# A change to a kernel

A Trainium2 kernel in Tile. Each change is traced through the code before it is run; then its result is given, and at the end why.

## The inputs

From the reference program:

~~~python
D_MODEL = 1024
BATCH = 1
SEQ = 256
DEPTH = 1
MEM_LEN = 256
POOL_WIDTH = D_MODEL // 2
POOL_WINDOWS = (2, 4, 8, 16)
POOL_GROUP = POOL_WIDTH // len(POOL_WINDOWS)
ATTN_WIDTH = D_MODEL - POOL_WIDTH
ATTN_HEAD_DIM = 64
ATTN_HEADS = ATTN_WIDTH // ATTN_HEAD_DIM
IN_WIDTH = POOL_WIDTH + 3 * ATTN_WIDTH
MOBA_BLOCK = 256
MOBA_TOPK = 3
Q_CHUNK = 16
XATTN_HEADS = 4
XATTN_HEAD_DIM = D_MODEL // XATTN_HEADS
D_FF = -(-8 * D_MODEL // (3 * 256)) * 256
DEEPNORM_ALPHA = (2.0 * DEPTH) ** 0.25
DEEPNORM_BETA = (8.0 * DEPTH) ** -0.25
LN_EPS = 1e-5
kernel_name = "hymba_pool_moba_deepnorm_layer"
_drawn_inputs = setup_inputs
def setup_inputs(seed: int = 0) -> dict:
    key = jax.random.key(seed)
    ks = jax.random.split(key, 20)
    f32 = jnp.float32
    nrm = lambda k, shape, s: jax.random.normal(k, shape, f32) * s
    L, D = DEPTH, D_MODEL
    return {
        "x": nrm(ks[0], (BATCH, SEQ, D), 1.0),
        "mem": nrm(ks[1], (BATCH, MEM_LEN, D), 1.0),
        "w_in": nrm(ks[2], (L, D, IN_WIDTH), D ** -0.5),
        "w_pool": nrm(ks[3], (L, len(POOL_WINDOWS), POOL_GROUP, POOL_GROUP), POOL_GROUP ** -0.5),
        "pool_scale": 1.0 + nrm(ks[4], (L, POOL_WIDTH), 0.02),
        "w_out": nrm(ks[5], (L, D, D), D ** -0.5 * DEEPNORM_BETA),
        "ln1_g": 1.0 + nrm(ks[6], (L, D), 0.02),
        "ln1_b": nrm(ks[7], (L, D), 0.02),
        "w_xq": nrm(ks[8], (L, D, D), D ** -0.5),
        "w_xkv": nrm(ks[9], (L, D, 2 * D), D ** -0.5),
        "w_xo": nrm(ks[10], (L, D, D), D ** -0.5 * DEEPNORM_BETA),
        "ln2_g": 1.0 + nrm(ks[11], (L, D), 0.02),
        "ln2_b": nrm(ks[12], (L, D), 0.02),
        "w_gate": nrm(ks[13], (L, D, D_FF), D ** -0.5),
        "w_up": nrm(ks[14], (L, D, D_FF), D ** -0.5),
        "w_down": nrm(ks[15], (L, D_FF, D), D_FF ** -0.5 * DEEPNORM_BETA),
        "ln3_g": 1.0 + nrm(ks[16], (L, D), 0.02),
        "ln3_b": nrm(ks[17], (L, D), 0.02),
    }
def setup_inputs(seed=0):
    import zlib
    import numpy as np
    out = dict(_drawn_inputs(seed))
    spreads = {}
    factors = {'pool_scale': 8.0,
     'ln1_b': 2.761,
     'ln2_g': 2.728,
     'ln2_b': 2.769,
     'ln3_g': 2.861,
     'ln3_b': 2.874}
    for name, (base, spread) in spreads.items():
        noise = np.random.default_rng([zlib.crc32(name.encode()), seed]).standard_normal(out[name].shape)
        drawn = base * np.exp(spread * noise) if base else spread * noise
        out[name] = __import__('jax').numpy.asarray(drawn.astype(out[name].dtype))
    for name, factor in factors.items():
        out[name] = (out[name] * factor).astype(out[name].dtype)
    return out
~~~

## The kernel

This version passes the check below. Lines that stand in the diff are not repeated here, as marked.

~~~python
from contextlib import ExitStack
import concourse.bass as bass
import concourse.tile as tile
from concourse import mybir
from concourse.masks import make_identity
from concourse._compat import with_exitstack
F32 = mybir.dt.float32
F32R = mybir.dt.float32r
AF = mybir.ActivationFunctionType
OP = mybir.AluOpType
AX = mybir.AxisListType
P = 128
D = 1024
S = 256
# ... lines 15 to 21 stand in the diff
FB = DFF // P
NFC = DFF // CW
WINDOWS = (2, 4, 8, 16)
PADW = 16
# ... lines 26 to 35 stand in the diff
    ln1_g, ln1_b, w_xq, w_xkv, w_xo, ln2_g, ln2_b, w_gate, w_up, w_down, ln3_g, ln3_b, out,
):
    nc = tc.nc
    cp = ctx.enter_context(tc.tile_pool(name="const", bufs=1))
    wp = ctx.enter_context(tc.tile_pool(name="weights", bufs=W_BUFS))
    ap = ctx.enter_context(tc.tile_pool(name="acts", bufs=A8_BUFS))
# ... lines 42 to 56 stand in the diff
    nc.gpsimd.memset(tri, 0.0)
    nc.gpsimd.affine_select(
        out=tri[:, P:], in_=tri[:, P:], compare_op=OP.is_ge, fill=NEG, base=0,
        pattern=[[-1, P]], channel_multiplier=1,
    )
# ... lines 62 to 154 stand in the diff
        pss = [bank(f"ps{j}").rearrange("p (h s) -> p h s", h=2) for j in range(2)]
        for h in range(2):
            for j in range(2):
                hs = slice(j * HD, (j + 1) * HD)
# ... lines 159 to 173 stand in the diff
            q0, q1 = probs[hp // 2, 0, j][:, hp % 2], probs[hp // 2, 1, j][:, hp % 2]
            nc.tensor.transpose(p0[:, j, :P], q0[:, :P], ident)
            nc.tensor.transpose(p0[:, j, P:], q1[:, :P], ident)
            nc.tensor.transpose(p1[:, j, :], q1[:, P:], ident)
        s0 = sp.tile([P, 2, S], F32, name="s0", bufs=2)
# ... lines 179 to 305 stand in the diff
            for kk in range(2):
# ... lines 307 to 402 stand in the diff
    import numpy as np
    import concourse.bacc as bacc
    from concourse.bass_utils import run_bass_kernel_spmd
    nc = bacc.Bacc("TRN2", target_bir_lowering=False, num_devices=1)
    arrays, args = {}, []
    for name in _INS:
        a = np.ascontiguousarray(inputs[name])
        a = a.reshape(a.shape[1:])
        arrays[f"in_{name}"] = a
        args.append(nc.dram_tensor(f"in_{name}", a.shape, mybir.dt.from_np(a.dtype), kind="ExternalInput").ap())
    args.append(nc.dram_tensor("out_0", (S, D), F32, kind="ExternalOutput").ap())
    with tile.TileContext(nc) as tc:
        decoder_layer(tc, *args)
    r = run_bass_kernel_spmd(nc, [arrays], core_ids=[0])
    return r.results[0]["out_0"].reshape(1, S, D)
~~~

## The check

Each version is built for the chip and then run in the instruction-level simulator with its race detector on. The run must end, and the outputs must be finite and agree with the reference within bounds. A version can fail by a data race, a semaphore race, a deadlock, NaN or inf, wrong values, a read of memory that it has not written, or a refusal by the build. The simulator fills memory that was never written with NaN and refuses most reads of bytes that still belong to an earlier tile. Tile gives a tile its slot at its first write; tiles of one tag take their slots in the order in which the code first writes them, while other ready work may be reordered; a deadlock over slots is found when the kernel is built.

## Change 1, to the kernel above

~~~diff
--- before.py
+++ after.py
@@ -15,7 +15,6 @@
 T = S // P
 KD = D // P
 CW = 256
-HEADS = 8
 HD = 64
 XH = 4
 DFF = 2816
@@ -26,10 +25,47 @@
 ALPHA = 2.0 ** 0.25
 EPS = 1e-5
 NEG = -3.0e38
-RAW_BUFS, W_BUFS = 5, 8
+RAW_BUFS, W_BUFS, AHEAD = 5, 8, 6
 A8_BUFS = 9
-LAST_T = 3
 PR_BUFS = 6
+def r32(t):
+    return t.bitcast(F32)
+class Stream:
+    def __init__(self, nc, pool):
+        self.nc, self.pool = nc, pool
+        self.src, self.tiles, self.notes = [], [], {}
+        self.used = 0
+    def add(self, src, parts=2):
+        n = src.shape[1] // parts
+        first = len(self.src)
+        self.src += [src[:, i * n:(i + 1) * n, :] for i in range(parts)]
+        return range(first, len(self.src))
+    def before(self, number, load):
+        self.notes.setdefault(number, []).append(load)
+    def prepare(self, upto):
+        nc = self.nc
+        while len(self.tiles) < min(upto, len(self.src)):
+            i = len(self.tiles)
+            for load in self.notes.pop(i, []):
+                load()
+            src = self.src[i]
+            raw = self.pool.tile(list(src.shape), F32, tag="raw", name=f"w{i}r", bufs=RAW_BUFS)
+            nc.sync.dma_start(raw, src)
+            hi = self.pool.tile(list(src.shape), F32R, tag="hi", name=f"w{i}h")
+            lo = self.pool.tile(list(src.shape), F32R, tag="lo", name=f"w{i}l")
+            nc.scalar.copy(hi, raw)
+            nc.vector.tensor_sub(lo, raw, r32(hi))
+            self.tiles.append((hi, lo))
+    def get(self, numbers, k):
+        n = self.src[numbers[0]].shape[1]
+        self.prepare(numbers[k // n] + 1)
+        hi, lo = self.tiles[numbers[k // n]]
+        return hi[:, k % n, :], lo[:, k % n, :]
+    def done(self, numbers, k):
+        n = self.src[numbers[0]].shape[1]
+        if k % n == n - 1:
+            self.used += 1
+            self.prepare(self.used + AHEAD)
 @with_exitstack
 def decoder_layer(
     ctx: ExitStack, tc: tile.TileContext, x, mem, w_in, w_pool, pool_scale, w_out,
@@ -42,15 +78,60 @@
     sp = ctx.enter_context(tc.tile_pool(name="small", bufs=3))
     pa = ctx.enter_context(tc.tile_pool(name="pacc", bufs=4, space=bass.MemoryType.PSUM))
     pb = ctx.enter_context(tc.tile_pool(name="pmisc", bufs=4, space=bass.MemoryType.PSUM))
+    ctx.enter_context(tc.manual_schedule())
     def a8(name, dt=F32):
         return ap.tile([P, KD, S], dt, tag="a8", name=name)
     def bank(name):
         return pb.tile([P, 512], F32, tag="b", name=name)
-    def r32(t):
-        return t.bitcast(F32)
+    def accbank(name):
+        return pa.tile([P, 512], F32, tag="acc", name=name)
+    ws = Stream(nc, wp)
+    def cols(w, c0, parts=2):
+        return ws.add(w[:, c0:c0 + CW].rearrange("(k p) n -> p k n", p=P), parts)
+    def rows(w, k0, c0):
+        return ws.add(w[k0 * P:(k0 + 2) * P, c0:c0 + D].rearrange("(k p) n -> p k n", p=P))
+    c_q = [cols(w_in, 512, 4), cols(w_in, 768)]
+    c_k = [cols(w_in, 1024 + c * CW) for c in range(2)]
+    c_v = [cols(w_in, 1536 + c * CW) for c in range(2)]
+    c_u = [cols(w_in, c * CW) for c in range(2)]
+    c_xk = [cols(w_xkv, c * CW) for c in range(4)]
+    c_mix = [rows(w_out, k, 0) for k in range(0, KD, 2)]
+    c_xv = [rows(w_xkv, k, D) for k in range(0, KD, 2)]
+    c_xq = [cols(w_xq, c * CW) for c in range(4)]
+    c_xo = [rows(w_xo, k, 0) for k in range(0, KD, 2)]
+    c_gu = [(cols(w_gate, c * CW), cols(w_up, c * CW)) for c in range(NFC)]
+    c_dn = [rows(w_down, k, 0) for k in range(0, FB, 2)]
     xt = ap.tile([P, T, D], F32, tag="a8", name="xt")
-    for t in range(T):
-        nc.sync.dma_start(xt[:, t, :], x[t * P:(t + 1) * P, :])
+    mt = ap.tile([P, T, D], F32, tag="a8", name="mt")
+    def load_x(c):
+        nc.sync.dma_start(xt[:, :, c * CW:(c + 1) * CW],
+                          x[:, c * CW:(c + 1) * CW].rearrange("(t p) d -> p t d", p=P))
+    def load_mem():
+        nc.sync.dma_start(mt, mem.rearrange("(t p) d -> p t d", p=P))
+    wpl = cp.tile([P, 4, P], F32, name="wpl")
+    psc = cp.tile([P, 4], F32, name="psc")
+    def load_pool():
+        nc.sync.dma_start(wpl, w_pool.rearrange("g c d -> c g d"))
+        with nc.allow_non_contiguous_dma(reason="512 scales"):
+            nc.sync.dma_start(psc, pool_scale.rearrange("(g d) -> d g", g=4))
+    gb = {}
+    def load_gb(i, g, b):
+        def load():
+            gb[i] = []
+            for v, tag in ((g, "g"), (b, "b")):
+                t = cp.tile([P, D], F32, tag=tag, name=f"{tag}{i}")
+                nc.sync.dma_start(t, v[None, :].to_broadcast([P, D]))
+                gb[i].append(t)
+        return load
+    load_x(0)
+    ws.before(c_q[0][1], lambda: load_x(1))
+    ws.before(c_q[0][2], lambda: load_x(2))
+    ws.before(c_q[0][3], lambda: load_x(3))
+    ws.before(c_v[1][0], load_mem)
+    ws.before(c_u[1][0], load_pool)
+    ws.before(c_mix[0][0], load_gb(1, ln1_g, ln1_b))
+    ws.before(c_xo[0][0], load_gb(2, ln2_g, ln2_b))
+    ws.before(c_dn[2][0], load_gb(3, ln3_g, ln3_b))
     ident = cp.tile([P, P], F32, name="ident")
     make_identity(nc, ident)
     tri = cp.tile([P, S], F32, name="tri")
@@ -62,93 +143,105 @@
     cnt = cp.tile([P, PADW], F32, name="cnt")
     nc.gpsimd.iota(cnt, pattern=[[1, PADW]], base=1, channel_multiplier=0,
                    allow_small_or_imprecise_dtypes=True)
-    fac = cp.tile([P, 4, PADW], F32, name="fac")
-    for g, w in enumerate(WINDOWS):
-        nc.vector.tensor_scalar(fac[:, g, :], cnt, float(w), 1.0 / w, op0=OP.min, op1=OP.mult)
-    nc.vector.reciprocal(fac, fac)
     mhalf = cp.tile([P, 1], F32, name="mhalf")
     nc.gpsimd.memset(mhalf, -0.5)
     upad = cp.tile([P, 4, PADW + S], F32, name="upad")
     nc.gpsimd.memset(upad[:, :, :PADW], 0.0)
-    def split(src, shape, name):
-        n = shape[1] // 2
-        his, los = [], []
-        for i in range(2):
-            sh = [shape[0], n, shape[2]]
-            raw = wp.tile(sh, F32, tag="raw", name=name + "_r", bufs=RAW_BUFS)
-            nc.sync.dma_start(raw, src[:, i * n:(i + 1) * n, :])
-            hi = wp.tile(sh, F32R, tag="hi", name=name + "_h")
-            lo = wp.tile(sh, F32R, tag="lo", name=name + "_l")
-            nc.scalar.copy(hi, raw)
-            nc.vector.tensor_sub(lo, raw, r32(hi))
-            his.append(hi)
-            los.append(lo)
-        return his, los
-    def at(parts, k):
-        n = parts[0].shape[1]
-        return parts[k // n][:, k % n, :]
-    def cols(w, c0, name):
-        return split(w[:, c0:c0 + CW].rearrange("(k p) n -> p k n", p=P), [P, KD, CW], name)
-    def rows(w, k0, c0, name):
-        return split(w[k0 * P:(k0 + 2) * P, c0:c0 + D].rearrange("(k p) n -> p k n", p=P),
-                     [P, 2, D], name)
-    def three(ps, wa, wb, xa, xb, start, stop):
-        nc.tensor.matmul(ps, wa, xa, start=start, stop=False)
-        nc.tensor.matmul(ps, wa, xb, start=False, stop=False)
-        nc.tensor.matmul(ps, wb, xa, start=False, stop=stop)
-    def proj_t(ps, w, f, xT):
-        (wh, wl), (xh, xl) = w, xT
-        s = slice(f * P, (f + 1) * P)
+    fac = cp.tile([P, 4, PADW], F32, name="fac")
+    def three(ps, w, y, start, stop):
+        (wa, wb), (ya, yb) = w, y
+        nc.tensor.matmul(ps, wa, ya, start=start, stop=False)
+        nc.tensor.matmul(ps, wa, yb, start=False, stop=False)
+        nc.tensor.matmul(ps, wb, ya, start=False, stop=stop)
+    def pair(hl, *ix):
+        return hl[0][ix], hl[1][ix]
+    ALL = slice(None)
+    def proj_t(pss, numbers, yT, last=True):
+        for f in range(2):
+            for k in range(KD):
+                hi, lo = ws.get(numbers, k)
+                s = slice(f * P, (f + 1) * P)
+                three(pss[f], (hi[:, s], lo[:, s]), pair(yT, ALL, k), k == 0, k == KD - 1)
+                if f == 1 and last:
+                    ws.done(numbers, k)
+                yield
+    def proj_n(ps, numbers, yT, t, last=True):
         for k in range(KD):
-            three(ps, at(wh, k)[:, s], at(wl, k)[:, s], xh[:, k, :], xl[:, k, :], k == 0, k == KD - 1)
-    def proj_n(accs, chunks, xT, ts, first, last):
-        xh, xl = xT
+            three(ps, pair(yT, ALL, k, slice(t * P, (t + 1) * P)), ws.get(numbers, k), k == 0, k == KD - 1)
+            if last:
+                ws.done(numbers, k)
+            yield
+    def proj_rows(acc, chunks, get, ts, ns, first, last, free):
         nk = 2 * len(chunks)
-        for c, (k0, (wh, wl)) in enumerate(chunks):
+        for c, (k0, numbers) in enumerate(chunks):
             for t in ts:
-                tsl = slice(t * P, (t + 1) * P)
                 for j in range(2):
-                    for n in range(2):
-                        ns = slice(n * 512, (n + 1) * 512)
-                        k = k0 + j
-                        i = 2 * c + j
-                        three(accs[t][n], xh[:, k, tsl], xl[:, k, tsl], at(wh, j)[:, ns], at(wl, j)[:, ns],
-                              first and i == 0, last and i == nk - 1)
-    def transposed(dst, tok, t, name):
-        h, l = dst
+                    i = 2 * c + j
+                    y = pair(get(k0 + j), ALL, slice(t * P, (t + 1) * P))
+                    hi, lo = ws.get(numbers, j)
+                    for n in ns:
+                        s = slice(n * 512, (n + 1) * 512)
+                        three(acc[t][n], y, (hi[:, s], lo[:, s]), first and i == 0, last and i == nk - 1)
+                    if free and t == ts[-1]:
+                        ws.done(numbers, j)
+                    yield
+    def run(gen, n=None):
+        while n is None or n > 0:
+            if next(gen, gen) is gen:
+                return False
+            n = None if n is None else n - 1
+        return True
+    def split(h, l, ps, scale=None):
+        nc.scalar.copy(h, ps)
+        nc.vector.tensor_sub(l, ps, r32(h))
+    def transpose_tok(dst, tok, t, k0):
+        ps = bank("tp")
+        for k in range(4):
+            nc.tensor.transpose(ps[:, k * P:(k + 1) * P], tok[:, (k0 + k) * P:(k0 + k + 1) * P], ident)
         ts = slice(t * P, (t + 1) * P)
-        for k0 in range(0, KD, 4):
-            ps = bank(name)
-            for k in range(4):
-                nc.tensor.transpose(ps[:, k * P:(k + 1) * P], tok[:, (k0 + k) * P:(k0 + k + 1) * P], ident)
-            v = ps.rearrange("p (k t) -> p k t", k=4)
-            nc.scalar.copy(h[:, k0:k0 + 4, ts], v)
-            nc.vector.tensor_sub(l[:, k0:k0 + 4, ts], v, r32(h[:, k0:k0 + 4, ts]))
+        split(dst[0][:, k0:k0 + 4, ts], dst[1][:, k0:k0 + 4, ts], ps.rearrange("p (k t) -> p k t", k=4))
     xT = (a8("xTh", F32R), a8("xTl", F32R))
-    for t in range(T):
-        transposed(xT, xt[:, t, :], t, "xtp")
     qkT = a8("qkT")
     qT, kT = qkT[:, 0:4, :], qkT[:, 4:8, :]
-    vt = cp.tile([P, T, 512], F32, name="vt")
-    for dst, c0, sc in ((qT, 512, HD ** -0.5), (kT, 1024, 1.0)):
-        for c in range(2):
-            w = cols(w_in, c0 + c * CW, "wqk")
-            ps = bank("pqk").rearrange("p (f t) -> p f t", f=2)
+    pss = [accbank(f"pq{f}")[:, :S] for f in range(2)]
+    for c in range(4):
+        ws.prepare(c + 1)
+        ps = bank("tx").rearrange("p (k t) -> p k t", k=2)
+        for k in range(2):
+            for t in range(T):
+                nc.tensor.transpose(ps[:, k, t * P:(t + 1) * P],
+                                    xt[:, t, (2 * c + k) * P:(2 * c + k + 1) * P], ident)
+        split(xT[0][:, 2 * c:2 * c + 2, :], xT[1][:, 2 * c:2 * c + 2, :], ps)
+        for k in range(2 * c, 2 * c + 2):
+            hi, lo = ws.get(c_q[0], k)
             for f in range(2):
-                proj_t(ps[:, f, :], w, f, xT)
-            nc.scalar.mul(dst[:, 2 * c:2 * c + 2, :], ps, sc)
-    def softmax(pt, nh, name):
-        mx = sp.tile([P, 4], F32, name="mx")
-        nc.vector.tensor_reduce(mx[:, :nh], pt, op=OP.max, axis=AX.X, negate=True)
-        return mx
-    def exps(dst, src, mx, nh):
-        sm = sp.tile([P, 4], F32, name="sm")
-        for j in range(nh):
+                s = slice(f * P, (f + 1) * P)
+                three(pss[f], (hi[:, s], lo[:, s]), pair(xT, ALL, k), k == 0, k == KD - 1)
+            ws.done(c_q[0], k)
+    for f in range(2):
+        nc.scalar.mul(qT[:, f, :], pss[f], HD ** -0.5)
+    for dst, numbers, sc in ((qT[:, 2:4, :], c_q[1], HD ** -0.5), (kT[:, 0:2, :], c_k[0], 1.0),
+                             (kT[:, 2:4, :], c_k[1], 1.0)):
+        ps = accbank("pqk").rearrange("p (f t) -> p f t", f=2)
+        run(proj_t([ps[:, f, :] for f in range(2)], numbers, xT))
+        nc.scalar.mul(dst, ps, sc)
+    for g, w in enumerate(WINDOWS):
+        nc.vector.tensor_scalar(fac[:, g, :], cnt, float(w), 1.0 / w, op0=OP.min, op1=OP.mult)
+    nc.vector.reciprocal(fac, fac)
+    def exps(dst, src, mx):
+        sm = sp.tile([P, 2], F32, name="sm", bufs=6)
+        for j in range(2):
             nc.scalar.activation(dst[:, j, :], src[:, j, :], AF.Exp, bias=mx[:, j:j + 1], scale=1.0,
                                  accum_out=sm[:, j:j + 1])
-        nc.vector.reciprocal(sm[:, :nh], sm[:, :nh])
-        for j in range(nh):
+        return sm
+    def scaled(dst, sm):
+        nc.vector.reciprocal(sm, sm)
+        for j in range(2):
             nc.vector.tensor_scalar(dst[:, j, :], dst[:, j, :], sm[:, j:j + 1], None, op0=OP.mult)
+    def negmax(src):
+        mx = sp.tile([P, 2], F32, name="mx", bufs=6)
+        nc.vector.tensor_reduce(mx, src, op=OP.max, axis=AX.X, negate=True)
+        return mx
     probs = {}
     def scores(hq, t):
         w = (t + 1) * P
@@ -159,15 +252,18 @@
                 hp = 2 * hq + h
                 nc.tensor.matmul(pss[j][:, h, :w], qT[hs, hp, t * P:(t + 1) * P], kT[hs, hp, :w],
                                  start=True, stop=True)
+        todo = []
         for j in range(2):
-            pr = sp.tile([P, 2, S], F32, name="pr", bufs=PR_BUFS)
-            nc.vector.tensor_add(pr[:, :, :w], pss[j][:, :, :w],
-                                 tri[:, None, S - w:].to_broadcast([P, 2, w]))
-            mx = softmax(pr[:, :, :w], 2, "a")
-            exps(pr[:, :, :w], pr[:, :, :w], mx, 2)
+            pr = sp.tile([P, 2, S], F32, name="pr", bufs=PR_BUFS)[:, :, :w]
+            nc.vector.tensor_add(pr, pss[j][:, :, :w], tri[:, None, S - w:].to_broadcast([P, 2, w]))
+            mx = negmax(pr)
+            todo.append((pr, exps(pr, pr, mx)))
             probs[hq, t, j] = pr
+        for pr, sm in todo:
+            scaled(pr, sm)
     cT = (a8("cTh", F32R), a8("cTl", F32R))
-    def attend(hp):
+    pts = {}
+    def probs_t(hp):
         p0 = bank("pt0").rearrange("p (j t) -> p j t", j=2)
         p1 = bank("pt1")[:, :S].rearrange("p (j t) -> p j t", j=2)
         for j in range(2):
@@ -179,127 +275,163 @@
         s1 = sp.tile([P, 2, P], F32, name="s1", bufs=2)
         nc.vector.tensor_copy(s0, p0)
         nc.scalar.copy(s1, p1)
+        pts[hp] = s0, s1
+    vt = cp.tile([P, T, 512], F32, name="vt")
+    def attend(hp):
+        s0, s1 = pts[hp]
         po = bank("po")
         for j in range(2):
             hs = slice(j * HD, (j + 1) * HD)
             vs = slice((2 * hp + j) * HD, (2 * hp + j + 1) * HD)
             nc.tensor.matmul(po[hs, :S], vt[:, 0, vs], s0[:, j, :], start=True, stop=False)
             nc.tensor.matmul(po[hs, P:S], vt[:, 1, vs], s1[:, j, :], start=False, stop=True)
-        nc.scalar.copy(cT[0][:, 4 + hp, :], po[:, :S])
-        nc.vector.tensor_sub(cT[1][:, 4 + hp, :], po[:, :S], r32(cT[0][:, 4 + hp, :]))
-    for c in range(2):
-        w = cols(w_in, 1536 + c * CW, "wv")
-        ps = bank("pv").rearrange("p (t n) -> p t n", t=2)
-        for t in range(T):
-            ts = slice(t * P, (t + 1) * P)
-            for k in range(KD):
-                three(ps[:, t, :], xT[0][:, k, ts], xT[1][:, k, ts], at(w[0], k), at(w[1], k),
-                      k == 0, k == KD - 1)
-        nc.scalar.copy(vt[:, :, c * CW:(c + 1) * CW], ps)
-    for hq in range(2):
-        for t in range(T):
-            scores(hq, t)
-        for h in range(2):
-            attend(2 * hq + h)
-    wpl = cp.tile([P, 4, P], F32, name="wpl")
-    nc.sync.dma_start(wpl, w_pool.rearrange("g c d -> c g d"))
-    psc = cp.tile([P, 4], F32, name="psc")
-    with nc.allow_non_contiguous_dma(reason="512 scales"):
-        nc.sync.dma_start(psc, pool_scale.rearrange("(g d) -> d g", g=4))
-    def pool_group(g):
+        split(cT[0][:, 4 + hp, :], cT[1][:, 4 + hp, :], po[:, :S])
+    pooled = {}
+    def windows(g):
         w = WINDOWS[g]
         cur, n = upad[:, g, :], 1
         while n < w:
-            nxt = sp.tile([P, PADW + S], F32, name="win", bufs=4)
+            nxt = sp.tile([P, PADW + S], F32, name="win", bufs=3)
             nc.vector.tensor_add(nxt[:, 2 * n - 1:], cur[:, 2 * n - 1:], cur[:, n - 1:PADW + S - n])
             cur, n = nxt, 2 * n
         nc.vector.tensor_mul(cur[:, PADW:2 * PADW], cur[:, PADW:2 * PADW], fac[:, g, :])
-        pl = sp.tile([P, S], F32, tag="win", name="pl", bufs=4)
-        nc.vector.scalar_tensor_tensor(pl, cur[:, PADW:], 1.0 / w, upad[:, g, PADW:],
+        pl = upad[:, g, PADW:]
+        nc.vector.scalar_tensor_tensor(pl, cur[:, PADW:], 1.0 / w, pl,
                                        op0=OP.mult, op1=OP.subtract)
+        pooled[g] = pl
+    def mix_pool(g):
         pm = bank("pm")
-        nc.tensor.matmul(pm[:, :S], wpl[:, g, :], pl, start=True, stop=True)
+        nc.tensor.matmul(pm[:, :S], wpl[:, g, :], pooled[g], start=True, stop=True)
         nc.scalar.activation(cT[0][:, g, :], pm[:, :S], AF.Copy, bias=0.0, scale=psc[:, g:g + 1])
         nc.vector.scalar_tensor_tensor(cT[1][:, g, :], pm[:, :S], psc[:, g:g + 1],
                                        r32(cT[0][:, g, :]), op0=OP.mult, op1=OP.subtract)
-    for c in range(2):
-        w = cols(w_in, c * CW, "wu")
-        ps = bank("pu").rearrange("p (f t) -> p f t", f=2)
-        for f in range(2):
-            proj_t(ps[:, f, :], w, f, xT)
-        nc.scalar.copy(upad[:, 2 * c:2 * c + 2, PADW:], ps)
-        for f in range(2):
-            pool_group(2 * c + f)
-    mt = ap.tile([P, T, D], F32, tag="a8", name="mt")
+    def do_v():
+        for c in range(2):
+            ps = accbank("pv").rearrange("p (t n) -> p t n", t=2)
+            for t in range(T):
+                yield from proj_n(ps[:, t, :], c_v[c], xT, t, t == T - 1)
+            nc.scalar.copy(vt[:, :, c * CW:(c + 1) * CW], ps)
+    def do_u():
+        for c in range(2):
+            ps = accbank("pu").rearrange("p (f t) -> p f t", f=2)
+            yield from proj_t([ps[:, f, :] for f in range(2)], c_u[c], xT)
+            nc.scalar.copy(upad[:, 2 * c:2 * c + 2, PADW:], ps)
+            for f in range(2):
+                windows(2 * c + f)
+    mT = (a8("mTh", F32R), a8("mTl", F32R))
+    xkT = a8("xkT")
+    def do_xk():
+        for c in range(4):
+            ps = accbank("pxk").rearrange("p (f t) -> p f t", f=2)
+            yield from proj_t([ps[:, f, :] for f in range(2)], c_xk[c], mT)
+            nc.scalar.copy(xkT[:, 2 * c:2 * c + 2, :], ps)
+    v, u, xk = do_v(), do_u(), do_xk()
+    scores(0, 0)
+    run(v, 4)
+    scores(0, 1)
+    run(v)
+    probs_t(0)
+    run(u, 4)
+    probs_t(1)
+    run(u, 4)
+    scores(1, 0)
+    attend(0)
+    run(u, 4)
+    scores(1, 1)
+    attend(1)
+    run(u)
     for t in range(T):
-        nc.sync.dma_start(mt[:, t, :], mem[t * P:(t + 1) * P, :])
-    mT = (a8("mTh", F32R), a8("mTl", F32R))
+        transpose_tok(mT, mt[:, t, :], t, 0)
     for t in range(T):
-        transposed(mT, mt[:, t, :], t, "mtp")
-    xkT = a8("xkT")
-    for c in range(4):
-        w = cols(w_xkv, c * CW, "wxk")
-        ps = bank("pxk").rearrange("p (f t) -> p f t", f=2)
-        for f in range(2):
-            proj_t(ps[:, f, :], w, f, mT)
-        nc.scalar.copy(xkT[:, 2 * c:2 * c + 2, :], ps)
-    def bcast(v, name, tag):
-        t = cp.tile([P, D], F32, tag=tag, name=name)
-        nc.sync.dma_start(t, v[None, :].to_broadcast([P, D]))
-        return t
-    def norm(dst, tok, acc, g, b, after=None):
-        r = sp.tile([P, D], F32, name="r", bufs=2)
-        dst = r if dst is None else dst
-        st = sp.tile([P, 2, 6], F32, name="st")
-        for n in range(2):
+        transpose_tok(mT, mt[:, t, :], t, 4)
+    run(xk, 4)
+    probs_t(2)
+    mix_pool(0)
+    run(xk, 6)
+    probs_t(3)
+    mix_pool(1)
+    run(xk, 6)
+    attend(2)
+    run(xk, 6)
+    attend(3)
+    mix_pool(2)
+    run(xk, 10)
+    mix_pool(3)
+    run(xk)
+    class Norm:
+        def __init__(self, i, tok, acc, dst=None):
+            self.i, self.tok, self.acc = i, tok, acc
+            self.r = sp.tile([P, D], F32, name="r", bufs=2)
+            self.dst = self.r if dst is None else dst
+            self.st = sp.tile([P, 2, 6], F32, name="st")
+        def add(self, n):
             ns = slice(n * 512, (n + 1) * 512)
-            nc.vector.scalar_tensor_tensor(r[:, ns], tok[:, ns], ALPHA, acc[n], op0=OP.mult, op1=OP.add)
-            nc.vector.bn_stats(st[:, n, :], r[:, ns])
-        mv = sp.tile([P, 2], F32, name="mv")
-        nc.vector.bn_aggr(mv, st)
-        rs = sp.tile([P, 1], F32, name="rs")
-        nc.vector.tensor_scalar(rs, mv[:, 1:2], EPS, None, op0=OP.add)
-        nc.gpsimd.tensor_tensor(rs, rs, mhalf, op=OP.pow)
-        for n in range(2):
+            nc.vector.scalar_tensor_tensor(self.r[:, ns], self.tok[:, ns], ALPHA, self.acc[n],
+                                           op0=OP.mult, op1=OP.add)
+            nc.vector.bn_stats(self.st[:, n, :], self.r[:, ns])
+        def stats(self):
+            self.mv = sp.tile([P, 2], F32, name="mv")
+            nc.vector.bn_aggr(self.mv, self.st)
+            self.rs = sp.tile([P, 1], F32, name="rs")
+            nc.vector.tensor_scalar(self.rs, self.mv[:, 1:2], EPS, None, op0=OP.add)
+            nc.gpsimd.tensor_tensor(self.rs, self.rs, mhalf, op=OP.pow)
+        def scale(self, n):
             ns = slice(n * 512, (n + 1) * 512)
-            nc.vector.scalar_tensor_tensor(r[:, ns], r[:, ns], mv[:, 0:1], g[:, ns],
+            g, b = gb[self.i]
+            nc.vector.scalar_tensor_tensor(self.r[:, ns], self.r[:, ns], self.mv[:, 0:1], g[:, ns],
                                            op0=OP.subtract, op1=OP.mult)
-            nc.vector.scalar_tensor_tensor(dst[:, ns], r[:, ns], rs, b[:, ns],
+            nc.vector.scalar_tensor_tensor(self.dst[:, ns], self.r[:, ns], self.rs, b[:, ns],
                                            op0=OP.mult, op1=OP.add)
-            if after is not None:
-                after(r, ns)
-    def accs(name):
-        return [[pa.tile([P, 512], F32, tag="acc", name=f"{name}{t}{n}") for n in range(2)] for t in range(T)]
-    def natural(w, c0, nk, xT, name, tail):
-        acc = accs(name)
-        chunks = [(k, rows(w, k, c0, "w" + name)) for k in range(0, nk, 2)] if tail is None else None
-        return acc, chunks
-    def project(w, c0, nk, xT, name, tail):
-        acc = accs(name)
-        ks = list(range(0, nk, 2))
-        head, rest = ks[:len(ks) - tail], ks[len(ks) - tail:]
-        for i, k in enumerate(head):
-            proj_n(acc, [(k, rows(w, k, c0, "w" + name))], xT, range(T), i == 0, not rest and i == len(head) - 1)
-        held = [(k, rows(w, k, c0, "w" + name)) for k in rest]
+    def project(chunks, get, held, norms):
+        acc = [[accbank(f"acc{t}{n}") for n in range(2)] for t in range(T)]
+        numbered = [(2 * i, c) for i, c in enumerate(chunks)]
+        head, rest = numbered[:len(chunks) - held], numbered[len(chunks) - held:]
+        if head:
+            yield from proj_rows(acc, head, get, range(T), range(2), True, False, True)
         for t in range(T):
-            if held:
-                proj_n(acc, held, xT, [t], not head, True)
-        return acc
-    g1, b1 = bcast(ln1_g, "g1", "g"), bcast(ln1_b, "b1", "b")
-    acc = project(w_out, 0, KD, cT, "mix", 2)
+            norm = norms(t, acc[t])
+            for n in range(2):
+                yield from proj_rows(acc, rest, get, [t], [n], not head, True, t == T - 1 and n == 1)
+                norm.add(n)
+            norm.stats()
+            yield norm
+    def normed(gen):
+        for got in gen:
+            if got is not None:
+                return got
     h1 = ap.tile([P, T, D], F32, tag="a8", name="h1")
+    mix = project(c_mix, lambda k: (cT[0][:, k], cT[1][:, k]), 2,
+                  lambda t, acc: Norm(1, xt[:, t, :], acc, h1[:, t, :]))
+    n0 = normed(mix)
+    for n in range(2):
+        n0.scale(n)
+    n1 = normed(mix)
+    run(mix)
+    for n in range(2):
+        n1.scale(n)
     h1T = (a8("h1Th", F32R), a8("h1Tl", F32R))
+    xv = ap.tile([P, T, D], F32, tag="a8", name="xv")
+    def do_xv():
+        acc = [[accbank(f"xv{t}{n}") for n in range(2)] for t in range(T)]
+        yield from proj_rows(acc, [(2 * i, c) for i, c in enumerate(c_xv)], lambda k: (mT[0][:, k], mT[1][:, k]),
+                             range(T), range(2), True, True, True)
+        for t in range(T):
+            for n in range(2):
+                nc.scalar.copy(xv[:, t, n * 512:(n + 1) * 512], acc[t][n])
+    gv = do_xv()
+    run(gv, 8)
     for t in range(T):
-        norm(h1[:, t, :], xt[:, t, :], acc[t], g1, b1)
-        transposed(h1T, h1[:, t, :], t, "h1tp")
-    xv = ap.tile([P, T, D], F32, tag="a8", name="xv")
-    acc = project(w_xkv, D, KD, mT, "xv", 0)
-    for t in range(T):
-        for n in range(2):
-            nc.scalar.copy(xv[:, t, n * 512:(n + 1) * 512], acc[t][n])
+        for k0 in (0, 4):
+            transpose_tok(h1T, h1[:, t, :], t, k0)
+            run(gv, 2)
+    run(gv)
     xqT = a8("xqT")
     oT = (a8("oTh", F32R), a8("oTl", F32R))
-    xpr = {}
+    xpr, xpt = {}, {}
+    def do_xq(h):
+        ps = accbank("pxq").rearrange("p (f t) -> p f t", f=2)
+        yield from proj_t([ps[:, f, :] for f in range(2)], c_xq[h], h1T)
+        nc.scalar.mul(xqT[:, 2 * h:2 * h + 2, :], ps, 256 ** -0.5)
     def xscores(h):
         ps = bank("xs").rearrange("p (t s) -> p t s", t=2)
         for t in range(T):
@@ -307,96 +439,102 @@
                 nc.tensor.matmul(ps[:, t, :], xqT[:, 2 * h + kk, t * P:(t + 1) * P], xkT[:, 2 * h + kk, :],
                                  start=kk == 0, stop=kk == 1)
         pr = sp.tile([P, 2, S], F32, name="xpr", tag="pr", bufs=PR_BUFS)
-        mx = softmax(ps, 2, "x")
-        exps(pr, ps, mx, 2)
+        scaled(pr, exps(pr, ps, negmax(ps)))
         xpr[h] = pr
-    def xattend(h):
+    def xprobs_t(h):
         pp = bank("xpt").rearrange("p (s t) -> p s t", s=2)
         for s in range(2):
             for t in range(T):
                 nc.tensor.transpose(pp[:, s, t * P:(t + 1) * P], xpr[h][:, t, s * P:(s + 1) * P], ident)
         st = sp.tile([P, 2, S], F32, name="xst", tag="s0", bufs=2)
         nc.vector.tensor_copy(st, pp)
+        xpt[h] = st
+    def xattend(h):
         po = bank("xo").rearrange("p (d t) -> p d t", d=2)
         for dd in range(2):
             for s in range(2):
                 c = h * 256 + dd * P
-                nc.tensor.matmul(po[:, dd, :], xv[:, s, c:c + P], st[:, s, :], start=s == 0, stop=s == 1)
-        nc.scalar.copy(oT[0][:, 2 * h:2 * h + 2, :], po)
-        nc.vector.tensor_sub(oT[1][:, 2 * h:2 * h + 2, :], po, r32(oT[0][:, 2 * h:2 * h + 2, :]))
-    for h in range(XH):
-        w = cols(w_xq, h * CW, "wxq")
-        ps = bank("pxq").rearrange("p (f t) -> p f t", f=2)
-        for f in range(2):
-            proj_t(ps[:, f, :], w, f, h1T)
-        nc.scalar.mul(xqT[:, 2 * h:2 * h + 2, :], ps, 256 ** -0.5)
-        xscores(h)
-        if h:
-            xattend(h - 1)
-    xattend(XH - 1)
-    g2, b2 = bcast(ln2_g, "g2", "g"), bcast(ln2_b, "b2", "b")
-    acc = project(w_xo, 0, KD, oT, "xo", LAST_T)
+                nc.tensor.matmul(po[:, dd, :], xv[:, s, c:c + P], xpt[h][:, s, :], start=s == 0, stop=s == 1)
+        split(oT[0][:, 2 * h:2 * h + 2, :], oT[1][:, 2 * h:2 * h + 2, :], po)
+    xq = [do_xq(h) for h in range(XH)]
+    run(xq[0])
+    run(xq[1], 4)
+    xscores(0)
+    run(xq[1])
+    run(xq[2], 4)
+    xscores(1)
+    run(xq[2], 6)
+    xprobs_t(0)
+    run(xq[2])
+    run(xq[3], 4)
+    xscores(2)
+    xattend(0)
+    run(xq[3], 6)
+    xprobs_t(1)
+    run(xq[3])
     h2 = ap.tile([P, T, D], F32, tag="a8", name="h2")
+    xo = project(c_xo, lambda k: (oT[0][:, k], oT[1][:, k]), 2,
+                 lambda t, acc: Norm(2, h1[:, t, :], acc, h2[:, t, :]))
+    xattend(1)
+    xprobs_t(2)
+    run(xo, 3)
+    xscores(3)
+    xattend(2)
+    run(xo, 5)
+    xprobs_t(3)
+    xattend(3)
     h2T = (a8("h2Th", F32R), a8("h2Tl", F32R))
-    for t in range(T):
-        norm(h2[:, t, :], h1[:, t, :], acc[t], g2, b2)
-        transposed(h2T, h2[:, t, :], t, "h2tp")
     gT = [(a8(f"gTh{i}", F32R), a8(f"gTl{i}", F32R)) for i in range(3)]
-    def gslot(f):
-        return gT[f // KD][0][:, f % KD], gT[f // KD][1][:, f % KD]
-    wg, wu = cols(w_gate, 0, "wg"), cols(w_up, 0, "wu")
-    for t in range(T):
-        ts = slice(t * P, (t + 1) * P)
-        ps = bank("pgn")
-        for i, w in enumerate((wg, wu)):
-            for k in range(KD):
-                three(ps[:, i * CW:(i + 1) * CW], h2T[0][:, k, ts], h2T[1][:, k, ts], at(w[0], k), at(w[1], k),
-                      k == 0, k == KD - 1)
-        sg = sp.tile([P, 512], F32, tag="pr", name="sg", bufs=PR_BUFS)
-        nc.scalar.activation(sg[:, :CW], ps[:, :CW], AF.Silu, bias=0.0, scale=1.0)
-        nc.vector.tensor_mul(sg[:, :CW], sg[:, :CW], ps[:, CW:])
+    n0 = normed(xo)
+    for n in range(2):
+        n0.scale(n)
+    n1 = normed(xo)
+    run(xo)
+    for k0 in (0, 4):
+        transpose_tok(h2T, h2[:, 0, :], 0, k0)
+    def first_gu(t):
+        ps = accbank("pgn")
+        for i, numbers in enumerate(c_gu[0]):
+            yield from proj_n(ps[:, i * CW:(i + 1) * CW], numbers, h2T, t, t == T - 1)
+        sg = sp.tile([P, 512], F32, tag="pr", name="sg", bufs=PR_BUFS)[:, :CW]
+        nc.scalar.activation(sg, ps[:, :CW], AF.Silu, bias=0.0, scale=1.0)
+        nc.vector.tensor_mul(sg, sg, ps[:, CW:])
+        yield sg
+    def first_gu_t(t, sg):
         pt = bank("pgt")
         for f in range(2):
             nc.tensor.transpose(pt[:, f * P:(f + 1) * P], sg[:, f * P:(f + 1) * P], ident)
-        v = pt[:, :CW].rearrange("p (f t) -> p f t", f=2)
-        nc.scalar.copy(gT[0][0][:, 0:2, ts], v)
-        nc.vector.tensor_sub(gT[0][1][:, 0:2, ts], v, r32(gT[0][0][:, 0:2, ts]))
+        ts = slice(t * P, (t + 1) * P)
+        split(gT[0][0][:, 0:2, ts], gT[0][1][:, 0:2, ts], pt[:, :CW].rearrange("p (f t) -> p f t", f=2))
+    for n in range(2):
+        n1.scale(n)
+    sg0 = normed(first_gu(0))
+    for k0 in (0, 4):
+        transpose_tok(h2T, h2[:, 1, :], 1, k0)
+    gu1 = first_gu(1)
+    run(gu1, 4)
+    first_gu_t(0, sg0)
+    sg1 = normed(gu1)
     for c in range(1, NFC):
-        wg, wu = cols(w_gate, c * CW, "wg"), cols(w_up, c * CW, "wu")
-        pg = bank("pg").rearrange("p (f t) -> p f t", f=2)
+        pg = accbank("pg").rearrange("p (f t) -> p f t", f=2)
         pu = bank("pu").rearrange("p (f t) -> p f t", f=2)
-        for f in range(2):
-            proj_t(pg[:, f, :], wg, f, h2T)
-        for f in range(2):
-            proj_t(pu[:, f, :], wu, f, h2T)
+        run(proj_t([pg[:, f, :] for f in range(2)], c_gu[c][0], h2T))
+        if c == 1:
+            first_gu_t(1, sg1)
+        run(proj_t([pu[:, f, :] for f in range(2)], c_gu[c][1], h2T))
         sg = sp.tile([P, 2, S], F32, name="sgt", tag="pr", bufs=PR_BUFS)
         nc.scalar.activation(sg, pg, AF.Silu, bias=0.0, scale=1.0)
         nc.vector.tensor_mul(sg, sg, pu)
         i, f = divmod(2 * c, KD)
-        nc.scalar.copy(gT[i][0][:, f:f + 2, :], sg)
-        nc.vector.tensor_sub(gT[i][1][:, f:f + 2, :], sg, r32(gT[i][0][:, f:f + 2, :]))
-    g3, b3 = bcast(ln3_g, "g3", "g"), bcast(ln3_b, "b3", "b")
-    acc = accs("dn")
-    ks = list(range(0, FB, 2))
-    def down(chunks, ts, first, last):
-        for c, (k0, (wh, wl)) in enumerate(chunks):
-            for t in ts:
-                tsl = slice(t * P, (t + 1) * P)
-                for j in range(2):
-                    gh, gl = gslot(k0 + j)
-                    for n in range(2):
-                        ns = slice(n * 512, (n + 1) * 512)
-                        i = 2 * c + j
-                        three(acc[t][n], gh[:, tsl], gl[:, tsl], at(wh, j)[:, ns], at(wl, j)[:, ns],
-                              first and i == 0, last and i == 2 * len(chunks) - 1)
-    for k in ks[:-LAST_T]:
-        down([(k, rows(w_down, k, 0, "wd"))], range(T), k == 0, False)
-    held = [(k, rows(w_down, k, 0, "wd")) for k in ks[-LAST_T:]]
+        split(gT[i][0][:, f:f + 2, :], gT[i][1][:, f:f + 2, :], sg)
+    dn = project(c_dn, lambda k: (gT[k // KD][0][:, k % KD], gT[k // KD][1][:, k % KD]), 3,
+                 lambda t, acc: Norm(3, h2[:, t, :], acc))
     for t in range(T):
-        down(held, [t], False, True)
-        def store(r, ns, t=t):
-            nc.sync.dma_start(out[t * P:(t + 1) * P, ns], r[:, ns])
-        norm(None, h2[:, t, :], acc[t], g3, b3, store)
+        norm = normed(dn)
+        for n in range(2):
+            norm.scale(n)
+            nc.sync.dma_start(out[t * P:(t + 1) * P, n * 512:(n + 1) * 512], norm.r[:, n * 512:(n + 1) * 512])
+    run(dn)
 _INS = ["x", "mem", "w_in", "w_pool", "pool_scale", "w_out", "ln1_g", "ln1_b", "w_xq", "w_xkv", "w_xo",
         "ln2_g", "ln2_b", "w_gate", "w_up", "w_down", "ln3_g", "ln3_b"]
 def kernel(**inputs):
~~~

### Trace

1. Hunks in order.
- Constants: `HEADS` and `LAST_T` go; `AHEAD = 6` arrives.
- `Stream`: tags `raw` (5), `hi` and `lo` (8 each), filled by number and look-ahead.
- `tc.manual_schedule()`, `accbank` (tag `acc`, 4 banks), column and row chunk lists, and loads attached to stream numbers (`xt`, `mt`, `wpl`, `psc`, tags `g` and `b`).
- `fac` moves later; the projections become generators.
- The query part is fused with the x transposes, on two `acc` banks.
- `mx`/`sm` become [P,2] with 6 buffers; `attend` is divided into `probs_t` and `attend`; `win` drops to 3; `pl` is now in place in `upad`.

2. Does the stream count its parts rightly? `c_q[0]` has 4 parts of n=2: numbers 0-3. `c_q[1]` is 4-5, `c_k` 6-9, `c_v` 10-13, `c_u` 14-17, `c_xk` 18-25. `c_mix`, `c_xv`, `c_xq` and `c_xo` take 8 each: 26-57. `c_gu` is 11×4: 58-101; `c_dn` is 11×2: 102-123. The other column parts have n=4, so `k % n == n - 1` fires at k=3 and 7. Row parts have n=1 and fire at each j. Each part is counted once: `proj_t` only with `f == 1`, `proj_n` only with `last`, `proj_rows` only with `free and t == ts[-1]`.

3. Can a `hi` slot be wanted before its old tile is used? Tile i is made by `done` once `used >= i - 5`; it takes the slot of i-8. Consumption follows stream order: v, u, xk, mix, xv, xq, xo, gu, dn, each exhausted before the next one's `done`. Thus i-8 has all its matmuls written earlier. First trip: `used`=1 prepares to 7, and tiles 0-6 need seven slots. Middle: first gate/up holds 58-61 over t=0, with `used`=58 and 64 tiles made. Last: dn holds three chunks, 118-123, with `used`=118, and 118+6=124 covers all six. `get` therefore never outruns eight slots. Raw has five, freed by the copy and subtraction directly after its DMA. No cycle.

4. Are the attached loads ahead of their readers, and behind the old readers of their slots? `load_x(c)` precedes stream part c, and `ws.prepare(c + 1)` precedes the transposes of columns 256c to 256c+255. Each pass reads only its own 256 columns. `load_mem` sits at 12 and `load_pool` at 16; both are emitted before u ends, while `mt` and `wpl` are read after `run(u)`. `load_gb(2)` is at 50, made at `used`=45, inside xq; both `n.scale` calls for layer 1 are before `gv`. `load_gb(3)` is at 106, made at `used`=101, after layer 2's scaling. Tags `g` and `b` with one slot hold.

5. Tag `a8`, nine slots, in first-write order: xt, xTh, xTl, qkT, mt, cTh, cTl, mTh, mTl make nine. xkT is tenth; xT's last reader is `run(u)` and qkT's is `scores(1, 1)`, both earlier. h1 reuses one of the rest. At h1T: mT(2), xkT, h1, h1T(2), then xv makes seven; xqT after `run(gv)`, with mT gone, and oT(2) give eight. h2 is written in `n0.scale` after xq[3], so h1T is free. Later h2, h2T(2) and gT(6) make nine; oT, xv, xkT and h1 are finished by `run(xo)`, before the first gT write. Closed.

6. Does an interleaving read something unwritten? xq steps: `xscores(0)` follows `run(xq[0])`; `xscores(2)` comes four steps into xq[3], after `run(xq[2])`. xo head is 2 chunks × 2 t × 2 j = 8 steps. Chunk 0 reads oT k 0,1 (head 0); chunk 1 reads k 2,3, written by `xattend(1)` before `run(xo, 3)`. 3+5=8 stops exactly at the eighth yield; the held part reads k 4-7 after `xattend(3)`. gv has 16 steps: 8+4×2=16, and the final `run(gv)` makes the xv copies before `xattend(0)`. Mix reads cT 0-7: attends give 4-7 and `mix_pool(0..3)` give 0-3, all earlier. `first_gu(0)` reads h2T rows for t=0 only, and those are transposed first; t=1 is transposed before `gu1`.

7. PSUM groups. The Trainium skill's PSUM page says a `first_mm` clears bits over the whole bank and the quadrants written, so two open groups that both use it cannot share a bank and quadrant. In the fused query loop f alternates per k, but `pss` are two separate `accbank`s. Elsewhere `proj_t` finishes f=0 over eight k before f=1 starts in the same bank; `proj_n` likewise for t, and for i in `pgn`. `proj_rows` has one bank per (t, n). Held calls pass `first = not head`, False, and last i = nk-1, so the sum is neither restarted nor left open. Four `acc` banks: mix's are read by `norm.add` before gv writes; xv's are copied before xq; xo's are read before `pgn`. Tag `b` lives only inside each helper, and `tx` and `pu` inside a loop trip.

8. Small tags. `pr`, six: scores(0,0), (0,1), (1,0) fill six; (1,1) needs the first two, read by `probs_t(0)` and `probs_t(1)` earlier. Later users hold at most a few. `s0`, two: at most pts 0,1, both attended before `probs_t(2)`; xst alternates with `xattend`. `r`, two: n0 is scaled before n1 begins. `win`, three: w=16 makes four, where the fourth reads the third and takes the first's slot, already read by the second. Written starts 1, 3, 7, 15 meet read starts 1, 3, 7. Closed.

9. `pl` in place: out and in1 are the same `upad` elements, in1 read elementwise. `windows` has finished reading raw u for g by then, and groups do not overlap. Inputs share start partition 0, so the Vector engine page's quadrant warning does not bite. `mix_pool` reads `pooled[g]` after `run(u)`. Its left-over zeros in the pad are untouched.

10. Operands: `three(ps, w, y)` computes wa·ya + wa·yb + wb·ya, and both argument orders (weights first in `proj_t`, activations first in `proj_n`) match the stationary need. `Norm.add` has one PSUM input, and in `stats` GpSimd touches only SBUF `rs` and `mhalf`. `negmax` yields [P,2] for two heads. `normed` returns the first non-None, the norm or `sg`; bare yields give None. `run` compares with the generator itself, so yielded objects do not end it.

11. Space, per partition: a8 73,728; weights 20,480+65,536; const ident 512, tri 1,024, cnt 64, fac 256, mhalf 4, upad 4,352, vt 4,096, wpl 2,048, psc 16, g/b 8,192, or 20,564; small pr 12,288, s0 4,096, s1 2,048, win 3,264, r 8,192, others 276, or 30,164. The sum is 210,472 against about 212,800 usable. Padding of the tiny tiles to 32 bytes adds several hundred bytes. Relative to before, `win` saves 1,088 and `mx`/`sm` grow at most 192.

12. Queues under code order: every wait found is on an instruction written earlier, so in-order queues cannot form a cycle. What `manual_schedule` checks remains a residual doubt.

13. Weighing: no fault followed to a failure. The riskiest access is the reuse of `hi`/`lo` slots by look-ahead, closed by `self.prepare(self.used + AHEAD)` with 6 below 8 and consumption in stream order. The forecast is a pass.

Verdict before the run: it passes the check (chance of passing: 86 in 100).

### Result

The version passed the check.

## Why change 1 passed

A near version deadlocked:

~~~text
DeadlockException: Deadlock detected!
Tile w25r_990 (needed by I-991, InstDMACopy from kernel.py::53) is waiting for a slot of tag 'raw' of pool 'weights' (bufs=5); all of that tag's slots are held by w20r_720, w21r_750, w22r_820, w23r_838, w24r_972.
Tile pr_664 (needed by I-665, InstTensorTensor from kernel.py::258) is waiting for a slot of tag 'pr' (without tag= or offset=, a tile's tag is its name) of pool 'small' (bufs=6); all of that tag's slots are held by pr_447, pr_454, pr_486, pr_493, pr_625, pr_632.
[cut]
~~~

From that version to this one:

~~~diff
--- before.py
+++ after.py
@@ -292,10 +292,10 @@
         cur, n = upad[:, g, :], 1
         while n < w:
-            nxt = sp.tile([P, PADW + S], F32, name="win", bufs=4)
+            nxt = sp.tile([P, PADW + S], F32, name="win", bufs=3)
             nc.vector.tensor_add(nxt[:, 2 * n - 1:], cur[:, 2 * n - 1:], cur[:, n - 1:PADW + S - n])
             cur, n = nxt, 2 * n
         nc.vector.tensor_mul(cur[:, PADW:2 * PADW], cur[:, PADW:2 * PADW], fac[:, g, :])
-        pl = sp.tile([P, S], F32, tag="win", name="pl", bufs=4)
-        nc.vector.scalar_tensor_tensor(pl, cur[:, PADW:], 1.0 / w, upad[:, g, PADW:],
+        pl = upad[:, g, PADW:]
+        nc.vector.scalar_tensor_tensor(pl, cur[:, PADW:], 1.0 / w, pl,
                                        op0=OP.mult, op1=OP.subtract)
         pooled[g] = pl
@@ -331,29 +331,30 @@
     scores(0, 1)
     run(v)
-    scores(1, 0)
-    run(u, 4)
-    scores(1, 1)
-    run(u, 4)
     probs_t(0)
     run(u, 4)
     probs_t(1)
     run(u, 4)
+    scores(1, 0)
     attend(0)
     run(u, 4)
+    scores(1, 1)
     attend(1)
     run(u)
-    probs_t(2)
     for t in range(T):
         transpose_tok(mT, mt[:, t, :], t, 0)
-    probs_t(3)
     for t in range(T):
         transpose_tok(mT, mt[:, t, :], t, 4)
+    run(xk, 4)
+    probs_t(2)
+    mix_pool(0)
+    run(xk, 6)
+    probs_t(3)
+    mix_pool(1)
+    run(xk, 6)
     attend(2)
+    run(xk, 6)
     attend(3)
-    mix_pool(0)
-    run(xk, 16)
-    mix_pool(1)
-    run(xk, 16)
     mix_pool(2)
+    run(xk, 10)
     mix_pool(3)
     run(xk)
~~~

The easiest break was tag `pr`: six slots, eight score tiles. `scores(0, 0)`, `scores(0, 1)` and `scores(1, 0)` take six; `scores(1, 1)` needs two back. All four hq=0 tiles are read by both `probs_t(0)` and `probs_t(1)`, because each takes one `hp % 2` half. Here both are written before `scores(1, 1)`, so its slots are free by an earlier instruction.

The near version wrote `scores(1, 0)` and `scores(1, 1)` before `probs_t(0)`. Its message says that `pr_664`, needed by I-665, waits while six `pr` tiles hold every slot. Under `tc.manual_schedule()` the written order evidently stood, and the release lay behind the waiting write. The `raw` wait on `w25r_990` is likely a consequence: the `tensor_sub` readers of `w20r_720` to `w24r_972` stand behind I-665 on Vector.

A second trap, not in the part of the message that is shown and not run alone: four `pl` tiles shared four `win` slots and lived until `mix_pool`, all after `run(u)`. Three would hold slots when group 3 needs two live windows. `pl = upad[:, g, PADW:]` removes it.

The rule, a slot is released only after its old tile's last access (here a read), which under `tc.manual_schedule()` should be written before the new write when all of that tag's slots are held, comes from the message and the code order.

On a chip. No chip run of this version is shown, and a pass in the simulator leaves that open.

The trace in hindsight. The forecast was right. Step 8 decided it: six `pr` tiles filled, and `scores(1, 1)` placed after `probs_t(0)` and `probs_t(1)`; its `win` count also holds, since the fourth window takes the first's slot after the second has read it. The recount agrees: stream numbers 0 to 123, 118+6=124, eight xo head steps, sixteen gv steps, and 210,472 bytes before padding. The result settles the doubt in step 12 about `manual_schedule` for this order, and the space margin in step 11.

To carry over. When work is interleaved by hand under a fixed schedule, count per tag the tiles whose last access is written later than the next first write. A tile read by two later helpers is released only after the second.
